# A change to a kernel

A Trainium2 kernel in raw Bass. Each change is traced through the code before it is run; then its result is given, and at the end why.

## The inputs

From the reference program:

~~~python
D_MODEL = 1024
BATCH = 1
SEQ = 512
DEPTH = 1
DEC_BATCH = 8
DEC_SEQ = 8
PAST_LEN = 1024
PAGE_SIZE = 128
SSM_WIDTH = D_MODEL // 2
SSM_GROUP = 16
SSM_GROUPS = SSM_WIDTH // SSM_GROUP
SSM_STATE = 64
N_HEADS = 8
N_KV_HEADS = 2
Q_PER_KV = N_HEADS // N_KV_HEADS
HEAD_DIM = 64
ATTN_WIDTH = N_HEADS * HEAD_DIM
KV_WIDTH = N_KV_HEADS * HEAD_DIM
WINDOW = 128
ROPE_DIM = HEAD_DIM // 4
ROPE_THETA = 500000.0
SPLITS = [SSM_WIDTH, SSM_WIDTH + ATTN_WIDTH, SSM_WIDTH + ATTN_WIDTH + KV_WIDTH,
          SSM_WIDTH + ATTN_WIDTH + 2 * KV_WIDTH, SSM_WIDTH + ATTN_WIDTH + 2 * KV_WIDTH + D_MODEL]
IN_WIDTH = SSM_WIDTH + ATTN_WIDTH + 2 * KV_WIDTH + 2 * D_MODEL
PEER_HEADS = 8
PEER_KEYS = 128
PEER_EXPERTS = PEER_KEYS * PEER_KEYS
PEER_KEY_DIM = 128
PEER_HALF = PEER_KEY_DIM // 2
PEER_TOPK = 16
PEER_BLOCK = 128
ALPHA = (2.0 * DEPTH) ** 0.25
BETA = (8.0 * DEPTH) ** -0.25
LN_EPS = 1e-5
NEG_INF = -1e30
kernel_name = "hybrid_s5_swa_peer_deepnorm_step"
~~~

The reference program's inputs, by name, type and shape:

~~~text
x_prompt: float32 [1, 512, 1024]
x_sample: float32 [8, 8, 1024]
cache_k_win: float32 [1, 8, 128, 2, 64]
cache_v_win: float32 [1, 8, 128, 2, 64]
state_ssm_re: float32 [1, 8, 32, 64]
state_ssm_im: float32 [1, 8, 32, 64]
w_in: float32 [1, 1024, 3328]
b_in: float32 [1, 3328]
ssm_a_re: float32 [1, 32, 64]
ssm_a_im: float32 [1, 32, 64]
ssm_log_dt: float32 [1, 32]
ssm_b_re: float32 [1, 32, 64, 16]
ssm_b_im: float32 [1, 32, 64, 16]
ssm_c_re: float32 [1, 32, 16, 64]
ssm_c_im: float32 [1, 32, 16, 64]
ssm_d: float32 [1, 512]
w_glu: float32 [1, 512, 2048]
b_glu: float32 [1, 2048]
attn_sinks: float32 [1, 8]
w_attn_up: float32 [1, 512, 1024]
w_out: float32 [1, 1024, 1024]
ln1_g: float32 [1, 1024]
ln1_b: float32 [1, 1024]
peer_wq: float32 [1, 1024, 1024]
peer_k1: float32 [1, 8, 128, 64]
peer_k2: float32 [1, 8, 128, 64]
peer_u: float32 [1, 16384, 1024]
peer_v: float32 [1, 16384, 1024]
ln2_g: float32 [1, 1024]
ln2_b: float32 [1, 1024]
~~~

## The kernel

This version passes the check below. Parts that the changes do not touch are left out, as marked.

~~~python
import math
from contextlib import ExitStack
import numpy as np
import concourse.bass as bass
from concourse import mybir
F32, U32 = mybir.dt.float32, mybir.dt.uint32
ALU, ACT = mybir.AluOpType, mybir.ActivationFunctionType
AX = mybir.AxisListType.X
DM, SEQ, NSEQ, STEP, PAST = 1024, 512, 8, 8, 1024
SSM, G, GC, NS = 512, 32, 16, 64
NH, NKV, HD, WIN, ROPE = 8, 2, 64, 128, 16
HP = NH // NKV
NE, KEYS, TOPK, HALF = 16384, 128, 16, 64
TOK = NSEQ * STEP + SEQ
CH = TOK // STEP
GP = G // 2
KT = DM // 128
ALPHA, EPS, NEG = 2.0 ** 0.25, 1e-5, -1e30
TILES = [(0, 64)] + [(64 + 128 * j, 128) for j in range(4)]
GROUPS = [[1, 0], [2, 3, 4]]
COLS = [(0, 192), (192, 384)]
# ... lines 22 to 40 stand in the diff
          ("sinkp", NH), ("sinks", NKV), ("iota", TOPK), ("bqkv", 768)]
SM, _c = {}, 0
for _n, _w in _SMALL:
    SM[_n] = (_c, _c + _w)
    _c += _w
# ... lines 46 to 51 stand in the diff
         ("s", 0, 1), ("gates", 0, 4), ("gates", 0, 5), ("pv", 0, 1), ("gates", 0, 6), ("gates", 0, 7), ("y", 0), ("y", 1), ("ht",)]
    s += [("merge", 0, m) for m in range(8)]
# ... lines 54 to 62 stand in the diff
        mix.append([("pv", j, kv)] + ([("s", *parts[n + 1])] if n + 1 < len(parts) else []))
    for m in range(8):
# ... lines 65 to 103 stand in the diff
        return [(("u", c, m), "A", [("u", m)]) for c in range(2) for m in range(4)]
    if k in ("ut", "uc"):
# ... lines 106 to 132 left out
    if k == "xt":
        return [(("xt", a[0], hf), "A", []) for hf in range(2)]
    if k == "wq":
# ... lines 136 to 142 stand in the diff
    if k == "g":
        return [(("g", *a), "A", [])]
    if k == "tr":
        return [(("tr", *a), "A", [("du", a[0])])]
    if k == "h":
        return [(("h", *a), "A", [])]
    if k == "v":
        sums = [(("va", t, hf), "D", []) for t in DENSE for hf in range(2)] if a[0] == 0 else []
        return sums + [(("v", *a), None, [("dv", a[0])])]
    if k == "fold_sum":
        return [(("po", 0, hf), "D", []) for hf in range(2)]
    return []
class Plan:
    def __init__(self):
        self.items = schedule()
        self.filled, self.drained, self.before, self.bank = {}, {}, {}, {}
        self.passed, self.index, self.pieces, self.stream, self.last_use = {}, {}, [], [], {}
        scores = self.items.index(("sc", ORDER[0], 0))
        scores_read = 0
        last, n, counts, turn, hot_turn, kinds = {}, 0, {"D": 0, "A": 0, "S": 0}, 0, 0, {}
        for at, item in enumerate(self.items):
            kinds[item[0]] = kinds.get(item[0], 0) + 1
            self.index[item] = kinds[item[0]]
            for key, who, pieces in item_jobs(item):
# ... lines 167 to 173 stand in the diff
                    bank = None
# ... lines 175 to 186 stand in the diff
                    self.drained[key] = who, counts[who]
                    self.before[key] = last.get(bank)
                    last[bank] = self.drained[key]
# ... lines 190 to 196 left out
                scores_read += 2
            self.passed[item] = (n, counts["D"], counts["A"], scores_read)
# ... lines 199 to 205 stand in the diff
        def sb(name, shape, dt=F32):
            return ctx.enter_context(nc.sbuf_tensor(name, shape, dt))
        def sem(name):
            return ctx.enter_context(nc.semaphore(name))
        wring = sb("wring", [128, PIECES, 1024])
        small = sb("small", [128, SMC])
        xT = sb("xT", [128, KT, TOK])
        hgT = sb("hgT", [128, 4, TOK])
# ... lines 214 to 229 left out
        def view(at, *dims):
            v = R[:, at:at + math.prod(dims)]
            if len(dims) == 2:
                v = v.rearrange("p (a b) -> p a b", a=dims[0])
            if len(dims) == 3:
                v = v.rearrange("p (a b c) -> p a b c", a=dims[0], b=dims[1])
            if len(dims) == 4:
                v = v.rearrange("p (a b c d) -> p a b c d", a=dims[0], b=dims[1], c=dims[2])
            return v
        ident = s("ident")
# ... lines 240 to 252 left out
        early = hgT[:, :, :].rearrange("p a b -> p (a b)")
# ... lines 254 to 261 left out
        sg = view(11008, 2, 8, 192)
        gateg = [view(2304, 2, 1, 192), view(23936, 2, 3, 384)]
# ... lines 264 to 271 stand in the diff
            return q2P0[:, h, :] if t else hgT[:, h // 2, 64 * (h % 2):64 * (h % 2) + 64]
        ln1, ln2 = view(11008, 2, DM), view(18176, 2, DM)
        x1 = [view(a, DM) for a in (0, 1024, 15104, 16128, 17152)]
        ring_u = [view(5888 + 1024 * i, DM) for i in range(U_RING)]
        ring_v = [view(a, DM) for a in (9984, 20224, 21248, 22272)] + [small[:, SM["h0"][0]:SM["h0"][0] + DM]]
        low_hot = [disc[:, 512 * i:512 * i + 512].rearrange("p (a b) -> p a b", a=HOTS) for i in range(2)]
        high_hot = [view(11776 + 512 * i, HOTS, 128) for i in range(2)]
        turned = [xT[:, 3 * i:3 * i + 3, 0:128] for i in range(2)]
# ... lines 280 to 287 stand in the diff
        eq = view(13056, NH * TOPK // 2, TOPK)
        acc = view(14080, DM)
        scr = view(2048, 256)
        v16, i16f = view(2304, 2, NH, TOPK), view(2560, 2, NH, TOPK)
        top = view(2816, NH, TOPK)
        posf, ef = view(2944, 2, NH * TOPK), view(3200, 2, NH * TOPK)
        gts, gtf = view(3456, 2, 128), view(3712, 64)
        hdot, hact, aact = view(3776, 2, 128), view(4032, 2, 128), view(4288, 2, 128)
        i16 = view(4544, 2, NH, TOPK).bitcast(U32)
        pos = view(4800, NH, TOPK).bitcast(U32)
        pos2 = view(4928, 2, NH * TOPK).bitcast(U32)
        idx, idxf = view(5184, 2, 128).bitcast(U32), view(5440, 64).bitcast(U32)
        bank = [ctx.enter_context(nc.psum_tensor(f"bank{i}", [128, 512], F32)) for i in range(8)]
        filled = sem("bank_filled")
        drained = {"D": sem("bank_drained_by_vector"), "A": sem("bank_drained_by_scalar"), "S": sem("scores_read_by_vector")}
        w_here = [sem(f"weights_in_slot{i}") for i in range(PIECES)]
        small_in, xT_in, caches_in, x_in, ln_in = (sem(n) for n in ("small_in", "xT_in", "caches_in", "x_in", "ln_in"))
        tables_in = sem("ssm_parameters_in")
        xT2_in, x2_in, ln2_in = sem("xT2_in"), sem("x2_in"), sem("ln2_in")
        vstep, astep, pstep = sem("vector_step"), sem("scalar_step"), sem("gpsimd_step")
        tables_ready = sem("ssm_tables_ready")
        toep_zero = sem("toeplitz_zeroed")
        kernel_ready = sem("impulse_response_ready")
        toep_in = sem("toeplitz_placed")
        states_ready, later_states = sem("chunk_states_ready"), sem("later_chunk_states_ready")
        roped = sem("rotary_done")
        scored = sem("scores_masked")
        expd_s = sem("exponentials_ready")
        probs = sem("probabilities_ready")
        sig = sem("gates_ready")
        merged = sem("merged_part_ready")
# ... lines 319 to 321 left out
        idx_s = sem("expert_indices_ready")
# ... lines 323 to 327 left out
        g_u = [sem(f"u_rows_in{i}") for i in range(len(ring_u))]
        g_v = [sem(f"v_rows_in{i}") for i in range(len(ring_v))]
        dots, v_used, v_used_d = sem("u_dot_done"), sem("v_rows_used"), sem("v_rows_used_by_vector")
        act_s, a_s, diag_s = sem("gelu_ready"), sem("activation_ready"), sem("diagonal_ready")
        y_s, y_out = sem("y_tile_ready"), sem("y_stored")
        kv_out, ssm_out, win_out = sem("kv_stored"), sem("ssm_stored"), sem("cached_window_stored")
        block = ctx.enter_context(nc.Block())
        def wait_item(eng, item):
            f, d, a, sc = plan.passed[item]
            eng.wait_ge(filled, f)
            eng.wait_ge(drained["D"], d)
            eng.wait_ge(drained["A"], a)
            if sc:
# ... lines 341 to 356 stand in the diff
            eng.dma_start(gates[g % 2].rearrange("p b c t -> p b (c t)"),
                          gates_out[:, :, GROUP * g:GROUP * g + GROUP, :].rearrange("b p c t -> p b (c t)")).then_inc(g_in[g % 2], 16)
        @block.sync
        def _(sp):
            xv = io["xT"].rearrange("(k p) n -> p k n", p=128)
            sp.dma_start(xT[:, :, 0:192], xv[:, :, 0:192]).then_inc(xT_in, 16)
# ... lines 363 to 370 stand in the diff
                    for t in GROUPS[1]:
                        t0, tn = TILES[t]
# ... lines 373 to 382 stand in the diff
                    load_gates(sp, 1)
                if p[0] == "du" and p[1] >= 2 * GROUP - 3 and (p[1] + 3) % GROUP == 0 and p[1] + 3 < CHUNKS:
                    g = (p[1] + 3) // GROUP
                    sp.wait_ge(dense_s, GROUP * (g - 1))
                    load_gates(sp, g)
        @block.gpsimd
        def _(pool):
            nc.gpsimd.memset(Tm[:, :, :], 0.0).then_inc(toep_zero, 1)
            for c, o in (("ckn", "kws"), ("cvn", "vws")):
                pool.dma_start(io[o][:, 0:WIN - STEP, :], io[c][:, STEP:WIN, :]).then_inc(win_out, 16)
            wait_item(pool, ("ut",))
            pool.dma_start(kc, io["kcT"]).then_inc(caches_in, 16)
# ... lines 395 to 423 left out
            nc.gpsimd.tensor_tensor(st1, st1, st2, ALU.add).then_inc(pstep, 1)
            pool.wait_ge(pstep, steps + 4)
            nc.gpsimd.tensor_tensor(fin[:, :, :, 1:1 + NSEQ], st1, Wst[:, :, :, 0:NSEQ], ALU.add).then_inc(later_states, 1)
            pool.wait_ge(later_states, 2)
            pool.dma_start(io["ssm"], fin[:, :, :, :].rearrange("p a b c -> p (a b c)")).then_inc(ssm_out, 16)
            for t in GROUPS[0]:
                t0, tn = TILES[t]
                pool.dma_start(x1[t][0:tn, :], io["x"][t0:t0 + tn, :]).then_inc(x_in, 16)
            wait_item(pool, ("merge", 0, 7))
# ... lines 433 to 455 stand in the diff
                                        bass.IndirectOffsetOnAxis(ind[:, k:k + 1], 0)).then_inc(g_v[q % V_RING], 16)
            for q in range(U_RING):
# ... lines 458 to 466 left out
        def _(pe):
            def enter(key):
                if plan.before[key]:
                    who, n = plan.before[key]
                    pe.wait_ge(drained[who], n)
                return bank[plan.bank[key]]
            def after(key):
# ... lines 474 to 482 stand in the diff
                    pe.wait_ge(xT2_in if c else xT_in, 16)
                    for m in range(4):
# ... lines 485 to 680 left out
            def do_sc(t, i):
# ... lines 682 to 685 left out
                for side in range(2):
                    rows = slice(64 * side, 64 * side + 64)
                    b = enter(("sc", t, side, i))
                    for h in range(4):
                        last = mm(b[0:tn, 128 * h:128 * h + 128], q2T(t, 4 * i + h)[rows], k12[rows, 4 * i + h, :],
                                  start=True, stop=True)
# ... lines 692 to 709 stand in the diff
                last.then_inc(filled, 1)
            def do_g(t, i):
                n = DENSE.index(t) * (128 // HOTS) + i
                pe.wait_ge(low_s, n + 1)
                pe.wait_ge(high_s, HOTS * (n + 1))
# ... lines 715 to 724 left out
                last.then_inc(filled, 1)
            def do_h(c):
# ... lines 727 to 733 stand in the diff
                pe.wait_ge(dense_s, c + 1)
                for j, t in enumerate(DENSE):
                    for hf in range(2):
                        b = enter(("va", t, hf)) if c == 0 else bank[2 * j + hf]
# ... lines 738 to 751 stand in the diff
        @block.vector
        def _(dve):
            V = nc.vector
            steps = [0]
            def step(ins):
                steps[0] += 1
                ins.then_inc(vstep, 1)
                dve.wait_ge(vstep, steps[0])
            def drain(key, ins):
                who, n = plan.drained[key]
                ins.then_inc(drained[who], 1)
                dve.wait_ge(drained[who], n)
# ... lines 764 to 944 left out
            def do_merge(g, m):
# ... lines 946 to 949 left out
                gt, q = gateg[g][:, m % 2, :, :], partg[g]
# ... lines 951 to 972 left out
            def do_wo(t):
# ... lines 974 to 976 left out
                for hf in range(2):
                    b = full(("wo", t, hf))
                    half = slice(512 * hf, 512 * hf + 512)
                    drain(("wo", t, hf), V.scalar_tensor_tensor(out=x1[t][0:tn, half], in0=x1[t][0:tn, half], scalar=ALPHA,
                                                                in1=b[0:tn, :], op0=ALU.mult, op1=ALU.add))
# ... lines 982 to 986 left out
                    drain(("wq", g, h), V.tensor_copy(q2B[h], b[:, 0:COLS[g][1]]))
            def top_keys(t, h):
                tn = TILES[t][1]
                for side in range(2):
                    b = full(("sc", t, side, h // 4))
                    sc = b[0:tn, 128 * (h % 4):128 * (h % 4) + 128]
                    va, vb = v16[0:tn, side, h, 0:8], v16[0:tn, side, h, 8:16]
# ... lines 994 to 998 left out
                    drain(("sc", t, side, h // 4), ins) if h % 4 == 3 else step(ins)
# ... lines 1000 to 1007 left out
                step(V.match_replace(out=rest, in_to_replace=top[0:tn, h, 0:8], in_values=cd, imm_value=-3.0e38))
# ... lines 1009 to 1022 stand in the diff
                step(V.tensor_scalar(pos2[0:tn, 0, half], p64, 4, None, ALU.logical_shift_right))
# ... lines 1024 to 1026 left out
                for side in range(2):
# ... lines 1028 to 1031 left out
                                         [tn, NH // 2, TOPK, TOPK]), ALU.mult))
                    step(V.tensor_reduce(ef[0:tn, side, half], eq[0:tn], AX, ALU.add))
# ... lines 1034 to 1040 stand in the diff
                step(V.reciprocal(rs, sm))
                V.tensor_tensor(gt, gt, rs.unsqueeze(2).broadcast_to([tn, NH // 2, TOPK]), ALU.mult).then_inc(idx_s, 1)
                dve.wait_ge(idx_s, 2 * n + part + 1)
            def do_top(t, h):
# ... lines 1045 to 1065 stand in the diff
                if q % STEP_SLOTS == GATE_LAG % STEP_SLOTS and 0 <= q - GATE_LAG < NQ:
                    gated((q - GATE_LAG) // STEP_SLOTS)
                if q == 128:
# ... lines 1069 to 1084 stand in the diff
                if n >= 2:
                    dve.wait_ge(filled, plan.filled[("g", DENSE[(n - 2) * HOTS // 128], (n - 2) % (128 // HOTS))])
                high, gate = turned[t % 2][:, 0, :], turned[t % 2][:, 2, :]
                for k in range(HOTS):
                    at = HOTS * i + k
                    V.tensor_scalar(high_hot[n % 2][:, k, :], iota, high[:, at:at + 1], gate[:, at:at + 1], ALU.is_equal, ALU.mult).then_inc(high_s, 1)
            def do_h(c):
# ... lines 1092 to 1095 left out
                dve.wait_ge(drained["A"], plan.drained[("h", c)][1])
                of = lambda x: x.rearrange("p (b t) -> p b t", t=BLOCK)
                V.tensor_tensor(of(A[c % 2]), of(hg[c % 2]), gates[g % 2][:, :, c % GROUP, :], ALU.mult).then_inc(dense_s, 1)
# ... lines 1099 to 1118 stand in the diff
        @block.scalar
        def _(act):
            S = nc.scalar
            steps = [0]
            def step(ins):
                steps[0] += 1
                ins.then_inc(astep, 1)
                act.wait_ge(astep, steps[0])
            def drain(key, ins):
                who, n = plan.drained[key]
                ins.then_inc(drained["A"], 1)
                act.wait_ge(drained["A"], n)
# ... lines 1131 to 1250 left out
            def do_xt(t):
                t0, tn = TILES[t]
                for hf in range(2):
                    b = full(("xt", t, hf))
                    drain(("xt", t, hf), copy(xT[:, 4 * hf:4 * hf + 4, t0:t0 + tn], b[:, :].rearrange("p (k n) -> p k n", k=4)[:, :, 0:tn]))
            def do_wq(g, h):
                if h % 2 == 0 or g == 0:
                    if h == 0:
                        wait_item(act, ("wo", GROUPS[g][-1]))
                    b = full(("wq", g, h))
                    if g == 0:
# ... lines 1262 to 1274 stand in the diff
                act.dma_start(gtf[64:128, :], gts[0:64, n % 2, 64:128]).then_inc(fold_in, 16)
                act.dma_start(x1[0][64:128, :], x1[0][0:64, :]).then_inc(fold_in, 16)
            def do_slot(q):
# ... lines 1278 to 1292 stand in the diff
                    wait_item(act, ("wq", 0, 7))
                if t - 2 in DENSE:
                    act.wait_ge(filled, plan.filled[("g", t - 2, 128 // HOTS - 1)])
                drain(("gt", t), copy(turned[t % 2], b[:, 0:384].rearrange("p (a n) -> p a n", a=3)))
            def low_hots(t, i):
                n = DENSE.index(t) * (128 // HOTS) + i
                if n >= 2:
                    act.wait_ge(filled, plan.filled[("g", DENSE[(n - 2) * HOTS // 128], (n - 2) % (128 // HOTS))])
# ... lines 1301 to 1305 left out
            def do_g(t, i):
# ... lines 1307 to 1311 left out
                blk, part = divmod(HOTS * n, BLOCK)
# ... lines 1313 to 1315 left out
                drain(("g", t, i), copy(stage[blk % 2].rearrange("p c t -> p t c")[:, part:part + HOTS, :], b[:, :].rearrange("p (t c) -> p t c", t=HOTS)))
                if part + HOTS == BLOCK:
                    act.dma_start(gates_out[blk], stage[blk % 2]).then_inc(g_out[blk % 2], 16)
            def do_tr(c, hf):
                b = full(("tr", c, hf))
                drain(("tr", c, hf), copy(UT[c % 2][:, 4 * hf:4 * hf + 4, :], b[:, :].rearrange("p (k n) -> p k n", k=4)))
            def do_h(c):
                if c >= 2:
                    act.wait_ge(dense_s, c - 1)
                b = full(("h", c))
                drain(("h", c), S.activation(hg[c % 2], b[:, 0:DT], ACT.Gelu))
# ... lines 1327 to 1333 stand in the diff
                    "wo": do_wo, "xt": do_xt, "wq": do_wq, "choose": do_choose, "fold": do_fold, "slot": do_slot, "gt": do_gt, "g": do_g,
                    "tr": do_tr, "h": do_h, "final": do_final}
# ... lines 1336 to 1342 left out
def packed_inputs(I):
# ... lines 1344 to 1347 left out
    wu, wq, wkv, wgs, wga = np.split(w_in, [512, 1024, 1280, 2304], axis=1)
    bu, bq, bkv, bgs, bga = np.split(b_in, [512, 1024, 1280, 2304])
    wq = wq.reshape(DM, NH, HD)[:, order].reshape(DM, 512)
    bq = bq.reshape(NH, HD)[order].reshape(512)
    kmaj = lambda w: w.reshape(-1, 128, w.shape[1]).transpose(1, 0, 2)
    wu, wq, wkv, wgs, wga = (kmaj(w) for w in (wu, wq, wkv, wgs, wga))
    glu, up = kmaj(f("w_glu")), kmaj(f("w_attn_up").reshape(NH, HD, DM)[order].reshape(512, DM))
    wo, wpq = kmaj(f("w_out")), kmaj(f("peer_wq"))
# ... lines 1356 to 1370 left out
    for t, (t0, tn) in enumerate(TILES):
# ... lines 1372 to 1376 left out
    for hf in range(2):
# ... lines 1378 to 1387 left out
    parts = {
        "ident": np.eye(128, dtype=np.float32), "fold": np.tile(np.eye(64, dtype=np.float32), (2, 1)),
# ... lines 1390 to 1408 left out
def kernel(**inputs):
# ... lines 1410 to 1412 left out
    arrays, io = {}, {}
    for name, a in packed_inputs(inputs).items():
        arrays["in_" + name] = a
        io[name] = nc.dram_tensor("in_" + name, a.shape, mybir.dt.from_np(a.dtype), kind="ExternalInput").ap()
    for name, shape in OUTS.items():
        io[name] = nc.dram_tensor("out_" + name, shape, F32, kind="ExternalOutput").ap()
# ... lines 1419 to 1425 left out
~~~

## The check

Each version is built for the chip and then run in the instruction-level simulator with its race detector on. The run must end, and the outputs must be finite and agree with the reference within bounds. A version can fail by a data race, a semaphore race, a deadlock, NaN or inf, wrong values, a read of memory that it has not written, or a refusal by the build. The simulator fills memory that was never written with NaN and refuses most reads of bytes that still belong to an earlier tile. The race detector takes semaphore waits and drains, with what follows from them, as order. Queue order serves between TensorE's matmuls and transposes, except in the row-tile case below; on another engine it does not order a compute instruction's write after an earlier compute instruction's read, whatever the distance. It also counts as data races, when nothing orders them, two engines on one PSUM bank and 32-partition quadrant, reads included; two matmuls from different row tiles of one tiling mode into one bank and quadrant; and two Pool instructions in which different Q7 cores both read or both write the same 16 partitions, the cores being counted from each operand's start partition. A wait on an engine's compute instruction covers its earlier compute instructions. Most reads of SBUF or PSUM bytes last written under another tensor's name are refused, padding included.

## Change 1, to the kernel above

~~~diff
--- before.py
+++ after.py
@@ -22,19 +22,21 @@
 FIRST = 24
 ORDER = [1, 0, 2, 3, 4]
 PIECES = 8
-DENSE = [2, 3, 4]
-DT = 128 * len(DENSE)
+GATHER, DENSE = [1, 0, 2], [3, 4]
+SELECT = [1, 3, 4, 0, 2]
+DT, D0 = 128 * len(DENSE), 320
 CHUNKS = NE // 128
-NQ = 128 + 64
-N_PE = 88
+SLOT_BASE = {1: 0, 0: 128, 2: 192}
+NQ = 128 + 64 + 128
 STEP_SLOTS = 4
 ACT_LAG, GATE_LAG, DIAG_LAG, ADD_LAG = 5, 6, 7, 8
 V_LAG = 4
-PRE = N_PE + ADD_LAG
-TOPS_AT = (9, 10, 12, 14, 16, 18, 20, 22, 24, 25)
 DIAGS = 8
 HOTS, BLOCK, GROUP = 4, 32, 8
 U_RING, V_RING = 4, 5
+TABLE_SLOTS = [1, 3, 5, 7]
+SPAN = {"qkv": 11, "turn": 2, "s": 8, "pv": 3, "gates": 10, "merge": 8, "wo": 14, "xt": 1, "wq": 5, "sc": 1, "top": 5, "choose": 9,
+        "gt": 1, "g": 2, "fold": 1}
 _SMALL = [("bu", 4), ("ident", 128), ("fold", 64), ("are", GP), ("aim", GP), ("ldt", GP), ("bb", 2 * GP * GC),
           ("cc", 2 * GP * GC), ("k12", NH * KEYS), ("maskp", 2 * WIN),
           ("h0", 2 * GP * NSEQ), ("dskip", G * GC), ("masks", 2 * (WIN + 64)), ("rope", 5 * ROPE), ("bgs", 8), ("bga", 8), ("bglu", 16),
@@ -46,6 +48,10 @@
 SMC = _c
 def n_slots(t):
     return 64 if t == 0 else 128
+def tile_of(q):
+    return 1 if q < 128 else 0 if q < 192 else 2
+def weighed_by_vector(q):
+    return q >= 96 + 32 or (q < 96 and q % 2 == 1)
 def schedule():
     s = [("tables",), ("u",), ("ut",), ("uc",), ("qkv", 0), ("qkv", 1), ("turn", 0), ("turn", 1), ("wt",), ("k",), ("ws",),
          ("rec",), ("ss",), ("gates", 0, 0), ("gates", 0, 1), ("pvs",), ("s", 0, 0), ("gates", 0, 2), ("gates", 0, 3), ("pv", 0, 0),
@@ -54,9 +60,12 @@
     s += [("wo", 1), ("wo", 0), ("xt", 1), ("xt", 0)] + [("wq", 0, h) for h in range(4)] + [("sc", 1, 0)]
     s += [("wq", 0, h) for h in range(4, 8)]
     s += [("top", 1, h) for h in range(4)] + [("sc", 1, 1), ("choose", 1, 0)]
+    def selection(t):
+        return [[("sc", t, 0), ("sc", t, 1), ("top", t, 0)] if t > 2 else [("sc", t, 0), ("top", t, 0)]] + \
+            [[("top", t, h)] for h in (1, 2, 3)] + [[("choose", t, 0)]] + \
+            [([] if t > 2 or h > 4 else [("sc", t, 1)]) + [("top", t, h)] for h in range(4, 8)] + \
+            [[("choose", t, 1)] + ([("gt", t)] if t in DENSE else [("fold",)] if t == 0 else [])]
     first = [[("top", 1, h)] for h in range(4, 8)] + [[("choose", 1, 1)]]
-    tops = [[("sc", 0, 0), ("top", 0, 0)]] + [[("top", 0, h)] for h in (1, 2, 3)] + [[("choose", 0, 0)], [("sc", 0, 1), ("top", 0, 4)]]
-    tops += [[("top", 0, h)] for h in (5, 6, 7)] + [[("choose", 0, 1), ("fold",)]]
     mix = [[("qkv", 2)], [("qkv", 3)], [("qkv", 4)], [("turn", 2), ("turn", 3), ("turn", 4), ("s", 1, 0)]]
     parts = [(j, kv) for j in range(1, 4) for kv in range(2)]
     for n, (j, kv) in enumerate(parts):
@@ -65,39 +74,45 @@
         mix += [[("gates", 1, m)], [("merge", 1, m)]]
     mix += [[("wo", 2)], [("wo", 3), ("xt", 2)], [("wo", 4), ("xt", 3)], [("xt", 4), ("wq", 1, 0)]]
     mix += [[("wq", 1, h)] for h in range(1, 8)]
-    mix = [(first.pop(0) if first else []) + entry + (tops.pop(0) if n in TOPS_AT else []) for n, entry in enumerate(mix)]
-    assert not tops and not first
+    mix = [(first.pop(0) if first else []) + entry for entry in mix]
     hots = []
-    for t in DENSE:
-        some = [[("sc", t, 0), ("sc", t, 1), ("top", t, 0)]] + [[("top", t, h)] for h in (1, 2, 3)] + [[("choose", t, 0)]]
-        some += [[("top", t, h)] for h in range(4, 8)] + [[("choose", t, 1), ("gt", t)]]
+    for t in [*DENSE, 0]:
+        some = selection(t)
         for n, entry in enumerate(some):
-            entry += hots[:len(hots) // (len(some) - n)]
-            hots = hots[len(hots) // (len(some) - n):]
+            take = -(-len(hots) // (len(some) - n))
+            entry += hots[:take]
+            hots = hots[take:]
         mix += some
-        hots = [("g", t, i) for i in range(128 // HOTS)]
-    mix += [hots[i:i + 4] for i in range(0, len(hots), 4)]
-    q = 0
-    for n, entry in enumerate(mix):
-        while q < PRE and q * len(mix) <= n * PRE:
+        hots = [("g", t, i) for i in range(128 // HOTS)] if t in DENSE else []
+    pre, q, at = 128, 0, 0
+    total = sum(SPAN[item[0]] for entry in mix for item in entry)
+    for entry in mix:
+        while q < pre and q * total <= at * pre:
             s.append(("slot", q))
             q += 1
         s += entry
-    s += [("slot", q) for q in range(q, PRE)] + [("evac",)]
+        at += sum(SPAN[item[0]] for item in entry)
+    s += [("slot", n) for n in range(q, pre)]
     s += [("tr", 0, 0), ("tr", 0, 1), ("tr", 1, 0), ("h", 0), ("tr", 1, 1)]
-    q, end = PRE, NQ + ADD_LAG
+    q, end, late = pre, NQ + ADD_LAG, selection(2)
     for c in range(CHUNKS):
         s += [("tr", c + 2, 0)] if c + 2 < CHUNKS else []
         s += [("h", c + 1)] if c + 1 < CHUNKS else []
-        while q < end and (q - PRE) * (CHUNKS - 4) <= c * (end - PRE):
+        if c % 2 == 0 and c >= 12 and late:
+            s += late.pop(0)
+        while q < end and (q - pre) * (CHUNKS - 6) <= c * (end - pre):
             s.append(("slot", q))
             q += 1
             if q == 128 + ADD_LAG:
-                s.append(("final", 1))
+                s += [("close",), ("final", 1)]
+            if q == 192 + ADD_LAG:
+                s += [("fold_sum",), ("final", 0)]
         s += [("tr", c + 2, 1)] if c + 2 < CHUNKS else []
         s.append(("v", c))
-    assert q == end
-    return s + [("fold_sum",)] + [("final", t) for t in DENSE] + [("final", 0)]
+        if q == end and ("final", 2) not in s:
+            s.append(("final", 2))
+    assert q == end and not late
+    return s + [("final", t) for t in DENSE]
 def item_jobs(item):
     k, a, ad = item[0], item[1:], "AD"
     if k == "u":
@@ -136,7 +151,7 @@
         return [(("wq", *a), ad[a[1] % 2] if a[0] else "A", [(a[0], "wq", a[1])])]
     if k == "sc":
         return [(("sc", a[0], side, a[1]), "S", []) for side in range(2)]
-    if k == "evac":
+    if k == "close":
         return [(("po", 1, hf), "D", []) for hf in range(2)]
     if k == "gt":
         return [(("gt", *a), "A", [])]
@@ -167,7 +182,7 @@
                 if key[0] == "po":
                     bank = 6 + key[2]
                 elif key[0] in ("tr", "h"):
-                    bank = 7 if key[0] == "tr" else 6
+                    bank = 5 if key[0] == "tr" else 4
                 elif key[0] == "va":
                     bank = 2 * DENSE.index(key[1]) + key[2]
                 elif key[0] == "v":
@@ -175,12 +190,12 @@
                 elif key[0] in ("gt", "g"):
                     bank, hot_turn = hot_turn % 2, hot_turn + 1
                 elif key[0] == "sc":
-                    bank = key[2] + (4 if key[3] == 0 or key[1] < 2 else 2)
+                    bank = key[2] + {1: 4, 0: 2, 2: 6}.get(key[1], 4 - 2 * key[3])
                 elif at < scores:
                     bank, turn = turn % 8, turn + 1
                 else:
                     bank, turn = turn % 4, turn + 1
-                n += key[0] != "va" and key[:2] != ("po", 1)
+                n += key[0] != "va"
                 self.filled[key], self.bank[key] = n, bank
                 if who:
                     counts[who] += 1
@@ -199,7 +214,12 @@
 def hybrid_step(nc, io):
     plan = Plan()
     pieces = plan.pieces + plan.stream
-    piece_no = {p: i for i, p in enumerate(pieces)}
+    slot_of, nth_of, before_in_slot, holds = {}, {}, {}, {}
+    for i, p in enumerate(pieces):
+        slot = i % PIECES if i < len(plan.pieces) else TABLE_SLOTS[(i - len(plan.pieces)) % len(TABLE_SLOTS)]
+        slot_of[p], before_in_slot[p] = slot, holds.get(slot)
+        nth_of[p] = nth_of[holds[slot]] + 1 if slot in holds else 1
+        holds[slot] = p
     gates_out = nc.dram_tensor("gates_by_chunk", (DT // BLOCK, 128, CHUNKS, BLOCK), F32, kind="Internal").ap()
     ctx = ExitStack()
     with ctx:
@@ -264,8 +284,7 @@
         partg = [view(2688, 2, 192), view(30848, 2, 384)]
         mTg = [view(23296, KT, 192), view(27776, KT, 384)]
         q2P0 = view(23296, NH, WIN)
-        q2B = [hgT[:, :, :].rearrange("p a b -> p (a b)")[:, DT * h:DT * h + DT] for h in range(6)] + \
-              [view(11008 + DT * h, DT) for h in range(2)]
+        q2B = [view(31488, 384)] + [wring[:, 2 * ((h - 1) // 2), 384 * ((h - 1) % 2):384 * ((h - 1) % 2) + 384] for h in range(1, NH)]
         def q2T(t, h):
             if t > 1:
                 return q2B[h][:, rel(t):rel(t) + TILES[t][1]]
@@ -280,8 +299,8 @@
         stage = [view(23296 + 4096 * i, CHUNKS, BLOCK) for i in range(2)]
         iota, gd = view(5632, 128), view(5504, 128)
         UT = [view(11008 + 1024 * i, KT, 128) for i in range(2)]
-        hg = [early[:, DT * i:DT * i + DT] for i in range(2)]
-        A = [early[:, 2 * DT + DT * i:2 * DT + DT * i + DT] for i in range(2)]
+        hg = [hgT[:, i, 192:192 + DT] for i in range(2)]
+        A = [hgT[:, 2 + i, 192:192 + DT] for i in range(2)]
         gates = [view(23296 + GROUP * DT * i, DT // BLOCK, GROUP, BLOCK) for i in range(2)]
         diag = small[:, SM["bb"][0]:SM["cc"][1]].rearrange("p (a b) -> p a b", a=DIAGS)
         cand = view(13056, TOPK, TOPK)
@@ -341,16 +360,15 @@
                 eng.wait_ge(drained["S"], sc)
         def group(t):
             return int(t > 1)
+        def set_of(t):
+            return GATHER.index(t) % 2
         def gates_of(t):
-            return gd if t in DENSE else gts[:, ORDER.index(t), :]
+            return gd if t in DENSE else gts[:, set_of(t), :]
         def rel(t):
             return TILES[t][0] - COLS[group(t)][0]
-        slot_base = {1: 0, 0: 128}
-        on_dve = [q >= N_PE for q in range(NQ)]
-        by_pe = [min(q + 1, N_PE) for q in range(NQ)]
-        by_dve = [max(q + 1 - N_PE, 0) for q in range(NQ)]
-        def tile_of(q):
-            return 1 if q < 128 else 0
+        on_dve = [weighed_by_vector(q) for q in range(NQ)]
+        by_dve = [sum(on_dve[:q + 1]) for q in range(NQ)]
+        by_pe = [q + 1 - by_dve[q] for q in range(NQ)]
         def wait_v_used(eng, q):
             eng.wait_ge(v_used_d if on_dve[q] else v_used, by_dve[q] if on_dve[q] else by_pe[q])
         def load_gates(eng, g):
@@ -363,8 +381,8 @@
             for i, p in enumerate(pieces):
                 if i == 1:
                     sp.dma_start(xT[:, :, 192:TOK], xv[:, :, 192:TOK]).then_inc(xT2_in, 16)
-                if i >= PIECES:
-                    sp.wait_ge(filled, plan.filled[plan.last_use[pieces[i - PIECES]]])
+                if before_in_slot[p]:
+                    sp.wait_ge(filled, plan.filled[plan.last_use[before_in_slot[p]]])
                 if p == (1, "wo", 0):
                     wait_item(sp, ("ht",))
                     sp.dma_start(ln2, io["lnp"].rearrange("p (a b) -> p a b", a=4)[:, 2:4, :]).then_inc(ln2_in, 16)
@@ -373,10 +391,10 @@
                         sp.dma_start(x1[t][0:tn, :], io["x"][t0:t0 + tn, :]).then_inc(x2_in, 16)
                 if p[0] in ("du", "dv"):
                     c = p[1]
-                    sp.dma_start(wring[:, i % PIECES, :], io["pu" if p[0] == "du" else "pv"][128 * c:128 * c + 128, :]).then_inc(w_here[i % PIECES], 16)
+                    sp.dma_start(wring[:, slot_of[p], :], io["pu" if p[0] == "du" else "pv"][128 * c:128 * c + 128, :]).then_inc(w_here[slot_of[p]], 16)
                 else:
-                    sp.dma_start(wring[:, i % PIECES, :], io["w"][i]).then_inc(w_here[i % PIECES], 16)
-                if i == len(plan.pieces) + PIECES - 1:
+                    sp.dma_start(wring[:, slot_of[p], :], io["w"][i]).then_inc(w_here[slot_of[p]], 16)
+                if i == len(plan.pieces) + len(TABLE_SLOTS) - 1:
                     for k in range(2):
                         sp.wait_ge(g_out[k], 16 * (DT // BLOCK // 2))
                     load_gates(sp, 0)
@@ -433,23 +451,20 @@
             pool.dma_start(ln1, io["lnp"].rearrange("p (a b) -> p a b", a=4)[:, 0:2, :]).then_inc(ln_in, 16)
             wait_item(pool, ("ht",))
             def place(q):
-                n, t = ORDER.index(tile_of(q)), tile_of(q)
-                k = q - slot_base[t]
-                return k, idxf if t == 0 else idx[:, n, :], n
+                t = tile_of(q)
+                return q - SLOT_BASE[t], idxf if t == 0 else idx[:, set_of(t), :]
             def u_row(q):
-                k, ind, n = place(q)
+                k, ind = place(q)
                 if q == 128:
                     pool.wait_ge(fold_in, 16 * 5)
-                if k == 0:
-                    pool.wait_ge(idx_s, 2 * n + 1 + n)
-                if q == 64:
-                    pool.wait_ge(idx_s, 2)
+                elif k == 0 or k == 64:
+                    pool.wait_ge(idx_s, 2 * SELECT.index(tile_of(q)) + (2 if k else 1))
                 if q >= U_RING:
                     pool.wait_ge(dots, q - U_RING + 1)
                 pool.indirect_dma_start(ring_u[q % U_RING], None, io["pu"],
                                         bass.IndirectOffsetOnAxis(ind[:, k:k + 1], 0)).then_inc(g_u[q % U_RING], 16)
             def v_row(q):
-                k, ind, n = place(q)
+                k, ind = place(q)
                 if q >= V_RING:
                     wait_v_used(pool, q - V_RING)
                 pool.indirect_dma_start(ring_v[q % V_RING], None, io["pv"],
@@ -474,9 +489,8 @@
                 who, n = plan.drained[key]
                 pe.wait_ge(drained[who], n)
             def arrived(*p):
-                i = piece_no[p]
-                pe.wait_ge(w_here[i % PIECES], 16 * (i // PIECES + 1))
-                return wring[:, i % PIECES, :]
+                pe.wait_ge(w_here[slot_of[p]], 16 * nth_of[p])
+                return wring[:, slot_of[p], :]
             mm, tr = nc.tensor.matmul, nc.tensor.transpose
             def do_u():
                 for c, (c0, cn) in enumerate(COLS):
@@ -692,18 +706,23 @@
                     last.then_inc(filled, 1)
             def do_slot(q):
                 j = q - ADD_LAG
-                if not 0 <= j < N_PE:
+                if not 0 <= j < NQ or on_dve[j]:
                     return
                 if j == 0:
                     enter(("po", 1, 0)), enter(("po", 1, 1))
-                pe.wait_ge(diag_s, j + 1)
+                d = by_pe[j] - 1
+                pe.wait_ge(diag_s, d + 1)
                 pe.wait_ge(g_v[j % V_RING], 16 * (j // V_RING + 1))
                 for hf in range(2):
-                    last = mm(bank[6 + hf][:, :], diag[:, j % DIAGS, :], ring_v[j % V_RING][:, 512 * hf:512 * hf + 512],
-                              start=j == 0, stop=j == N_PE - 1)
+                    last = mm(bank[6 + hf][:, :], diag[:, d % DIAGS, :], ring_v[j % V_RING][:, 512 * hf:512 * hf + 512],
+                              start=d == 0, stop=False)
                 last.then_inc(v_used, 1)
+            def do_close():
+                pe.wait_ge(v_used_d, by_dve[127])
+                for hf in range(2):
+                    mm(bank[6 + hf][:, :], ident, acc[:, 512 * hf:512 * hf + 512], start=False, stop=True).then_inc(filled, 1)
             def do_gt(t):
-                pe.wait_ge(idx_s, 2 * ORDER.index(t) + 2)
+                pe.wait_ge(idx_s, 2 * SELECT.index(t) + 2)
                 b = enter(("gt", t))
                 for i, of in enumerate((ef[:, 0, :], ef[:, 1, :], gd)):
                     last = tr(b[:, 128 * i:128 * i + 128], of, ident)
@@ -727,7 +746,7 @@
                 b = enter(("h", c))
                 after(("tr", c, 1))
                 for k in range(KT):
-                    last = mm(b[:, 0:DT], UT[c % 2][:, k, :], xT[:, k, COLS[1][0]:TOK], start=k == 0, stop=k == KT - 1)
+                    last = mm(b[:, 0:DT], UT[c % 2][:, k, :], xT[:, k, D0:TOK], start=k == 0, stop=k == KT - 1)
                 last.then_inc(filled, 1)
             def do_v(c):
                 w = arrived("dv", c)
@@ -738,14 +757,14 @@
                         last = mm(b[:, :], A[c % 2][:, 128 * j:128 * j + 128], w[:, 512 * hf:512 * hf + 512], start=c == 0, stop=c == CHUNKS - 1)
                 last.then_inc(filled, 1)
             def do_fold_sum():
-                pe.wait_ge(v_used_d, by_dve[NQ - 1])
+                pe.wait_ge(v_used_d, by_dve[191])
                 for hf in range(2):
                     b = enter(("po", 0, hf))
                     mm(b[0:64, :], s("fold"), acc[:, 512 * hf:512 * hf + 512], start=True, stop=True).then_inc(filled, 1)
             here = {"u": do_u, "ut": do_ut, "uc": do_uc, "wt": do_wt, "k": do_k, "ws": do_ws, "y": do_y, "ht": do_ht, "qkv": do_qkv,
                     "turn": do_turn, "ss": do_ss, "pvs": do_pvs, "s": do_s, "pv": do_pv, "gates": do_gates, "merge": do_merge,
                     "wo": do_wo, "xt": do_xt, "wq": do_wq, "sc": do_sc, "slot": do_slot, "gt": do_gt, "g": do_g, "tr": do_tr, "h": do_h,
-                    "v": do_v, "fold_sum": do_fold_sum}
+                    "v": do_v, "close": do_close, "fold_sum": do_fold_sum}
             for item in plan.items:
                 if item[0] in here:
                     here[item[0]](*item[1:])
@@ -1009,14 +1028,14 @@
                 step(V.max(out=top[0:tn, h, 8:16], in_=rest))
                 step(V.max_index(out=pos[0:tn, h, 8:16], in_max=top[0:tn, h, 8:16], in_values=rest))
             def do_choose(t, part):
-                n, tn = ORDER.index(t), TILES[t][1]
+                n, tn = SELECT.index(t), TILES[t][1]
                 heads, half = slice(4 * part, 4 * part + 4), slice(64 * part, 64 * part + 64)
                 if t == DENSE[0] and part == 0:
                     step(V.scalar_tensor_tensor(out=iota.rearrange("p (a b) -> p a b", a=8),
                                                 in0=s("iota")[:, 0:8].unsqueeze(2).broadcast_to([128, 8, TOPK]), scalar=float(TOPK),
                                                 in1=s("iota").unsqueeze(1).broadcast_to([128, 8, TOPK]), op0=ALU.mult, op1=ALU.add))
-                if t > DENSE[0] and part == 0:
-                    dve.wait_ge(filled, plan.filled[("gt", t - 1)])
+                if n and SELECT[n - 1] in DENSE and part == 0:
+                    dve.wait_ge(filled, plan.filled[("gt", SELECT[n - 1])])
                 gt = gates_of(t)[0:tn, half].rearrange("p (h k) -> p h k", h=NH // 2)
                 p64 = pos[0:tn, heads].rearrange("p h k -> p (h k)")
                 V.tensor_tensor(gt, top[0:tn, heads], top[0:tn, heads, 0:1].broadcast_to([tn, NH // 2, TOPK]), ALU.subtract).then_inc(sc_s, 1)
@@ -1034,7 +1053,7 @@
                 if t not in DENSE:
                     step(V.scalar_tensor_tensor(out=ef[0:tn, 0, half], in0=ef[0:tn, 0, half], scalar=float(KEYS), in1=ef[0:tn, 1, half],
                                                 op0=ALU.mult, op1=ALU.add))
-                    step(V.tensor_copy(idx[0:tn, n, half], ef[0:tn, 0, half]))
+                    step(V.tensor_copy(idx[0:tn, set_of(t), half], ef[0:tn, 0, half]))
                 dve.wait_ge(sce_s, 2 * n + part + 1)
                 sm, rs = stat[0:tn, 20:24], stat[0:tn, 28:32]
                 step(V.tensor_reduce(sm, gt, AX, ALU.add))
@@ -1045,21 +1064,25 @@
                 top_keys(t, h)
             def gated(c):
                 t = tile_of(STEP_SLOTS * c)
-                n, k = ORDER.index(t), STEP_SLOTS * c - slot_base[t]
-                gt = gtf if t == 0 else gts[:, 0, :]
+                n, k = set_of(t), STEP_SLOTS * c - SLOT_BASE[t]
+                gt = gtf if t == 0 else gts[:, n, :]
                 dve.wait_ge(act_s, c + 1)
                 k = slice(k, k + STEP_SLOTS)
                 V.tensor_tensor(aact[:, n, k], hact[:, n, k], gt[:, k], ALU.mult).then_inc(a_s, 1)
             def add_row(q):
                 t = tile_of(q)
-                n, k = ORDER.index(t), q - slot_base[t]
+                n, k = set_of(t), q - SLOT_BASE[t]
                 dve.wait_ge(a_s, q // STEP_SLOTS + 1)
                 dve.wait_ge(g_v[q % V_RING], 16 * (q // V_RING + 1))
-                if k == 0:
+                if by_dve[q] > 1:
+                    dve.wait_ge(v_used_d, by_dve[q] - 1)
+                if q == SLOT_BASE[t] or by_dve[q] == 1:
+                    if t == 0:
+                        dve.wait_ge(filled, plan.filled[("po", 1, 1)])
+                    if t == 2:
+                        dve.wait_ge(filled, plan.filled[("po", 0, 1)])
                     V.tensor_scalar(acc, ring_v[q % V_RING], aact[:, n, k:k + 1], None, ALU.mult).then_inc(v_used_d, 1)
                 else:
-                    if by_dve[q] > 1:
-                        dve.wait_ge(v_used_d, by_dve[q] - 1)
                     V.scalar_tensor_tensor(out=acc, in0=ring_v[q % V_RING], scalar=aact[:, n, k:k + 1], in1=acc,
                                            op0=ALU.mult, op1=ALU.add).then_inc(v_used_d, 1)
             def do_slot(q):
@@ -1069,16 +1092,12 @@
                     dve.wait_ge(fold_in, 16 * 5)
                 if q < NQ:
                     t = tile_of(q)
-                    n, k = ORDER.index(t), q - slot_base[t]
+                    n, k = set_of(t), q - SLOT_BASE[t]
                     dve.wait_ge(g_u[q % U_RING], 16 * (q // U_RING + 1))
                     V.tensor_tensor_reduce(out=ring_u[q % U_RING], in0=ring_u[q % U_RING], in1=x1[t], scale=1.0, scalar=0.0,
                                            op0=ALU.mult, op1=ALU.add, accum_out=hdot[:, n, k:k + 1]).then_inc(dots, 1)
-                if N_PE <= q - ADD_LAG < NQ:
+                if 0 <= q - ADD_LAG < NQ and on_dve[q - ADD_LAG]:
                     add_row(q - ADD_LAG)
-            def do_evac():
-                dve.wait_ge(v_used, N_PE)
-                for hf in range(2):
-                    drain(("po", 1, hf), V.tensor_copy(acc[:, 512 * hf:512 * hf + 512], bank[6 + hf][:, :]))
             def do_g(t, i):
                 n = DENSE.index(t) * (128 // HOTS) + i
                 dve.wait_ge(drained["A"], plan.drained[("gt", t)][1])
@@ -1099,20 +1118,20 @@
             def do_final(t):
                 tn = TILES[t][1]
                 dve.wait_ge(ln2_in, 16)
-                if t == 1:
-                    dve.wait_ge(v_used_d, by_dve[127])
-                    step(V.scalar_tensor_tensor(out=x1[1], in0=x1[1], scalar=ALPHA, in1=acc, op0=ALU.mult, op1=ALU.add))
+                if t == 2:
+                    dve.wait_ge(v_used_d, by_dve[NQ - 1])
+                    step(V.scalar_tensor_tensor(out=x1[t], in0=x1[t], scalar=ALPHA, in1=acc, op0=ALU.mult, op1=ALU.add))
                 else:
                     for hf in range(2):
                         half = slice(512 * hf, 512 * hf + 512)
-                        key = ("va", t, hf) if t else ("po", 0, hf)
-                        dve.wait_ge(filled, plan.filled[key if t == 0 else ("v", CHUNKS - 1)])
+                        key = ("va", t, hf) if t in DENSE else ("po", t, hf)
+                        dve.wait_ge(filled, plan.filled[("v", CHUNKS - 1) if t in DENSE else key])
                         drain(key, V.scalar_tensor_tensor(out=x1[t][0:tn, half], in0=x1[t][0:tn, half], scalar=ALPHA,
                                                           in1=bank[plan.bank[key]][0:tn, :], op0=ALU.mult, op1=ALU.add))
                 layer_norm(x1[t][0:tn, :], x1[t][0:tn, :], tn, ln2).then_inc(y_s, 1)
             here = {"tables": do_tables, "wt": do_wt, "k": do_k, "ws": do_ws, "rec": do_rec, "qkv": do_qkv, "ss": do_ss, "pvs": do_pvs,
                     "s": do_s, "pv": do_pv, "merge": do_merge, "wo": do_wo, "wq": do_wq, "top": do_top, "choose": do_choose,
-                    "slot": do_slot, "evac": do_evac, "g": do_g, "h": do_h, "final": do_final}
+                    "slot": do_slot, "g": do_g, "h": do_h, "final": do_final}
             for item in plan.items:
                 if item[0] in here:
                     here[item[0]](*item[1:])
@@ -1262,13 +1281,13 @@
                         step(copy(q2T(0, h), b[:, 0:64]))
                     drain(("wq", g, h), copy(q2B[h] if g else q2T(1, h), b[:, 0:COLS[g][1]] if g else b[:, 64:192]))
             def do_choose(t, part):
-                n, tn = ORDER.index(t), TILES[t][1]
+                n, tn = SELECT.index(t), TILES[t][1]
                 half = slice(64 * part, 64 * part + 64)
                 act.wait_ge(sc_s, 2 * n + part + 1)
                 S.activation(gates_of(t)[0:tn, half], gates_of(t)[0:tn, half], ACT.Exp).then_inc(sce_s, 1)
             def do_fold():
-                n = ORDER.index(0)
-                act.wait_ge(idx_s, 2 * n + 2)
+                n = set_of(0)
+                act.wait_ge(idx_s, 2 * SELECT.index(0) + 2)
                 act.dma_start(idxf[0:64, :], idx[0:64, n % 2, 0:64]).then_inc(fold_in, 16)
                 act.dma_start(idxf[64:128, :], idx[0:64, n % 2, 64:128]).then_inc(fold_in, 16)
                 act.dma_start(gtf[0:64, :], gts[0:64, n % 2, 0:64]).then_inc(fold_in, 16)
@@ -1278,15 +1297,16 @@
                 j = q - ACT_LAG
                 if j % STEP_SLOTS == 0 and 0 <= j < NQ:
                     t = tile_of(j)
-                    n, k = ORDER.index(t), slice(j - slot_base[t], j - slot_base[t] + STEP_SLOTS)
+                    n, k = set_of(t), slice(j - SLOT_BASE[t], j - SLOT_BASE[t] + STEP_SLOTS)
                     act.wait_ge(dots, j + STEP_SLOTS)
                     S.activation(hact[:, n, k], hdot[:, n, k], ACT.Gelu).then_inc(act_s, 1)
                 j = q - DIAG_LAG
-                if 0 <= j < N_PE:
+                if 0 <= j < NQ and not on_dve[j]:
+                    d = by_pe[j] - 1
                     act.wait_ge(a_s, j // STEP_SLOTS + 1)
-                    if j >= DIAGS:
-                        act.wait_ge(v_used, j - DIAGS + 1)
-                    S.activation(diag[:, j % DIAGS, :], ident, ACT.Copy, scale=aact[:, 0, j:j + 1]).then_inc(diag_s, 1)
+                    if d >= DIAGS:
+                        act.wait_ge(v_used, d - DIAGS + 1)
+                    S.activation(diag[:, d % DIAGS, :], ident, ACT.Copy, scale=aact[:, set_of(tile_of(j)), j:j + 1]).then_inc(diag_s, 1)
             def do_gt(t):
                 b = full(("gt", t))
                 if t == DENSE[0]:
@@ -1327,7 +1347,7 @@
             def do_final(t):
                 t0, tn = TILES[t]
                 deviation(tn)
-                act.wait_ge(y_s, [1, *DENSE, 0].index(t) + 1)
+                act.wait_ge(y_s, [1, 0, 2, *DENSE].index(t) + 1)
                 act.dma_start(io["y"][t0:t0 + tn, :], x1[t][0:tn, :]).then_inc(y_out, 16)
             here = {"tables": do_tables, "u": do_u, "ut": do_ut, "uc": do_uc, "wt": do_wt, "k": do_k, "ws": do_ws, "y": do_y, "ht": do_ht,
                     "turn": do_turn, "ss": do_ss, "pvs": do_pvs, "s": do_s, "pv": do_pv, "gates": do_gates, "merge": do_merge,
~~~

### Trace

1. The diff, in order.
 - Constants: DENSE becomes [3, 4], GATHER [1, 0, 2], SELECT [1, 3, 4, 0, 2], DT 256, NQ 320; N_PE, PRE and TOPS_AT go.
 - schedule: selections for 3, 4, 0 in the mix, tile 2's selection ("late") inside the chunk loop, "close" replaces "evac", finals move.
 - Plan: tr in bank 5, h in bank 4, sc banks per tile; ("po",1) now counts in filled.
 - Weight slots: the stream uses slots 1, 3, 5, 7 only.
 - Buffers: q2B moves to view(31488) and wring slots 0, 2, 4, 6; hg and A move into hgT columns 192 to 447.
 - Gather: by_pe/by_dve from weighed_by_vector; idx_s by SELECT; diag by d; acc merged into PSUM by an identity matmul; finals reordered.

2. Split of rows. weighed_by_vector: q<96 odd gives 48 rows on VectorE; 96 to 127 go to TensorE; q>=128 is all VectorE. So by_dve[127]=48, by_pe[127]=80, by_dve[191]=112, by_dve[319]=240. TensorE starts at j=0 with start=True (d=0); the last is d=79. do_close follows at q=136 reached, so slot 135 (j=127) is already issued. It waits v_used_d>=48, then adds ident times acc with stop=True. Bits are set by start on each bank, so the add accumulates. filled rises twice, matching two po keys now counted in n. Closes.

3. acc reuse. Is acc overwritten by tile 0 while close reads it? Tile 0's first row q=128 comes from slot 136, by_dve[128]=49. In add_row, q==SLOT_BASE[0]=128, t==0: waits filled for ("po",1,1), the second close matmul. TensorE order makes both complete. VectorE's slot 136 comes after close in the items. For TensorE, close follows slot 135 and needs only by_dve[127]. Does VectorE emit final(1) first, which waits for filled of po 1? It does, and that is satisfied. Tile 2: q=192 waits po(0,1), fold_sum issued when q=200 and waiting by_dve[191]=112. Slot 199 yields j=191. Closes. First row: q=1, by_dve[1]=1, writes acc by tensor_scalar; q==SLOT_BASE[1]=0 is not on VectorE. Closes.

4. acc beyond. acc = view(14080,1024) spans 14080 to 15103. UT spans 11008 to 13055; eq and cand at 13056, eq being 64*16=1024 wide, to 14079. x1[1..] at 1024; x1[2] 15104. acc's first write is now at slot 9, early in the mix rather than after it. What lies in view 14080 earlier? sg = view(11008, 2, 8, 192) is 3072 long, 11008 to 14079. So acc is clear of sg. ln1 11008 to 13055. high_hot 11776 to 12799. The region 14080 to 15103 was used by acc formerly only from evac on, after the mix. Other views in that range sit in omitted lines; not determined.

5. high_hot against UT. tr 0 comes after all g of tile 4, as hots for t=4 are spread in tile 0's selection and exhausted: ten entries, take=ceil(32/10), all consumed at the last. UT drain by ScalarE at 11008 overlaps high_hot 11776 to 12799 read by TensorE in g. The ScalarE drain of the last g waited filled, and g matmuls precede. Closes. But late selection of tile 2 runs with UT live: eq and cand at 13056 are past UT. scr at 2048, v16 2304 and so on are low. Stats fine.

6. turned and xT. turned = xT[:, 3i:3i+3, 0:128], columns 0 to 127 of tokens; D0=320 is tile 3's start (64+256), so h reads columns 320 to 575. Tile 2's columns unaffected. DT 256 fits hg.

7. hgT. hg and A use hgT columns 192 to 447, in planes 0 to 3. q2T(0,h) and q2T(1,h): tile 0 uses hgT[:, h//2, 64*(h%2):+64], columns 0 to 127; tile 1 uses q2P0. Selection of tile 0 precedes the chunks. `early` region (hgT flattened) holds other phases; the first h follows. gelu write at columns 192+: who last read? q2B formerly lived in hgT; now not. Attention readers are finished before wo. The drain full(h) follows filled chain. Closes.

8. q2B in wring. q2B[h], h=1..7: slot 2*((h-1)//2), so slots 0,0,2,2,4,4,6, columns to 768. Written by wq(1,h) drains, by ScalarE or VectorE. Which pieces occupy slots 0, 2, 4, 6 then? plan.pieces are dealt i%8, the wq group 1 pieces last. Key pieces are [(1,"wq",h)], h=0..7: eight consecutive pieces if they are the last. If len(plan.pieces)%8==r, (1,"wq",h) is in slot (r+h)%8. With r=0, piece (1,"wq",h) is in slot h. q2B[1] goes to slot 0, whose piece (1,wq,0) was consumed. q2B[2] slot 0. q2B[3] goes to slot 2 whose piece wq,2 is consumed before wq 3. q2B[4] slot 2; q2B[5], [6] slot 4, piece wq 4 consumed; q2B[7] slot 6, piece wq 6 consumed. q2B[0] at 31488. The pattern fits r=0 exactly.

9. Is r=0? Most piece list lengths come from omitted jobs. Old code used stream slot i%PIECES likewise. Pieces counted: u 4, then qkv, gates, merge, wo and wq, per group. The new layout is consistent with r=0, and TABLE_SLOTS odd after it. Is the drain of q2B[1] ordered after wq(1,0)'s matmul? Filling wq(1,1) follows on TensorE and the drain waits filled. Closes. Is the DMA write of slot 0 seen by the drain writer? The matmul waited w_here. Closes.

10. Stream in slots 1,3,5,7. before_in_slot for the first du piece is the last piece in slot 1, (1,wq,1); waits filled of its last use. w_here count uses nth_of. Each wait is 16*nth; the next DMA to that slot is held by last use. Closes. Order of stream: tr c and v c pieces; four slots hold du 0, du 1, dv 0, du 2 or so. At chunk c: tr(c+2,0) uses du(c+2), v(c) uses dv(c). last_use of du is tr(c,1). Stream order by first use: du0, du1, du2, dv0, du3, dv1. The fifth, du3, waits du0's last use tr(0,1), done. Always progressing. load_gates at i==len+3 is dv0, after g_out waits: fine, since du0 to du2 are enough for tr. At du c, `p[1] >= 2*GROUP-3`: du 13 loads group 2, waiting dense_s 8. du13 is tr in chunk 11, v(7) gives dense_s 8. Does SP block du13 before? The load follows du13, waiting on dense_s>=8, h(7), long past. But dv11 is then queued after. Closes.

11. 31488 and partg. view(31488,384): partg[1] = view(30848, 2, 384) spans 30848 to 31615, overlapping by 128. Written by wq(1,0) after merges 1 complete and wo(4). Closes. stage at 23296 and 27392 plus 4096 = 31488: CHUNKS*BLOCK is 4096, so stage[1] spans 27392 to 31487. Clear. gates: GROUP*DT=2048, from 23296 to 27391. But q2B for tile 2 lives until the late sc, in view(31488) and wring even slots, untouched by the stream. Closes. q2P0 at 23296 is tile 1's, and mTg as before.

12. PSUM with tile 2. sc(2,0) and sc(2,1) use banks 6+side. po(1), po(0) also occupy 6 and 7. Late starts at c=12. Pre is 128, slots 128 to 327 spread over c to 122: q-128<=c*200/122. At c=12, q about 148, so close (q=136) is past, po(1) drained by final(1): at c about 5. Late entries: nine or ten at c=12,14,...: selection(2) has 10 entries, c=12 to 30. sc(2,0) at 12, sc(2,1) at c=22 (entry 5, h=4; also... the condition `t > 2 or h > 4` gives sc only at h=4). fold_sum at q=200: (200-129)*122/200, c about 43. sc last read c=28. Order in enter via before[key]=last[bank]. Closes. Tile 2 indices at choose by c=30; u_row(192) is at slot 188, c about 37. u_row 192 waits idx_s 2*4+1=9, then 10. Closes.

13. sc banks for other tiles: tile 1 in 4,5; tile 0 in 2,3; tiles 3,4: 4-2*key[3], so 4,5 and 2,3. va uses 0 to 3, h 4, tr 5. In the mix, general items use turn%4, banks 0 to 3, sharing with sc tile 3's 2,3; `before` guards each. gt/g in banks 0,1. At v(0), enter va waits drained. Does h on bank 4 wait for the sc read? before covers it as "S".

14. idx sets. set_of: 1→0, 0→1, 2→0. hdot, aact and idx set 0 reused by tile 2. idx[:,0] rewritten at c=20 while u and v indirect DMAs of tile 1 must be done: v_row 127 read at slot 135 is consumed by c=12; VectorE final(1) waited filled close, after v_used. Pool's DMA read index is then complete. gts set 0: gated of tile 1 done on VectorE; the ScalarE Exp rewrites after sc_s. aact set 0 read by ScalarE diag: gated writes of q=192 follow close. Closes. gd: choose(0) waits gt(4); choose after tile 3 waits gt(3). For tile 4, SELECT[n-1]=3, yes; for 0, 4, yes; gts then used but ef shared. ef for tile 2 after fold reads only idx. Closes.

15. final order: y_s [1,0,2,3,4]; final(2) appended in the first chunk with q==end, then finals 3, 4. x1[2] is tile 2's, loaded whole. layer_norm uses stat and `deviation`, interleaved with late choose's stat on VectorE and ScalarE in item order. xt 2 was made as before. The riskiest access is q2B's writes into slots 0, 2, 4, 6, closed by w_here and the filled chain; acc's early region (step 4) stays partly unseen. Every printed line closes, and a pass is the forecast.

Verdict before the run: it passes the check (chance of passing: 66 in 100).

### Result

The version deadlocked.

~~~text
DeadlockException: Deadlock detected!
simulate(): machine quiescent with 6 timeline(s) still parked — deadlock:
  Core 0: DVE waits for an instruction of its own.
  Core 0: DVE is stuck at I-13713 (EventSemaphore, just before kernel.py:1129): bank_drained_by_vector (Sem101) is 98 and must be >= 102. DVE I-13714 (TensorScalarPtr, kernel.py:1129) would add 1, but comes 1 instruction after this wait, on the same engine; 6 more instructions would add to it.
  Core 0: SP is stuck at I-302 (DMACopy, kernel.py:394): bank_filled (Sem100) is 360 and must be >= 363. PE I-6854 (Matmult, kernel.py:743) would add 1, but comes 4 instructions after I-6850, where PE is stuck; 488 more instructions would add to it.
  Core 0: PL is stuck at I-2267 (RegisterMove, just before kernel.py:464): u_dot_done (Sem159) is 136 and must be >= 137. DVE I-19033 (ISA, kernel.py:1097) would add 1, but comes 11 instructions after I-13713, where DVE is stuck; 183 more instructions would add to it.
  Core 0: PE is stuck at I-6850 (EventSemaphore, just before kernel.py:743): bank_drained_by_scalar (Sem102) is 238 and must be >= 239. ACT I-17495 (Activation, kernel.py:1154) would add 1, but comes 2 instructions after I-17491, where ACT is stuck; 361 more instructions would add to it.
  Core 0: ACT is stuck at I-17491 (Activation, kernel.py:1267): variance_ready (Sem136) is 5 and must be >= 6. DVE I-13722 (TensorScalarPtr, kernel.py:986) would add 1, but comes 5 instructions after I-13713, where DVE is stuck; 4 more instructions would add to it.
~~~

## Trying a fix

DVE, in do_final(1), has made the drain of ("po", 1, 0) and waits for its count: bank_drained_by_vector is 98, the plan wants 102. The gap is four. item_jobs hands the four "va" jobs (tiles 3 and 4, two halves) to ("v", 0), so Plan numbers them 98 to 101, ahead of "po". VectorE drains them last, in the finals of DENSE. Moving tile 1's drain from "evac", before the chunks, to "close" and ("final", 1) inside them set this off; tile 0's pair, moved ahead of the DENSE finals, has the same slip. PL, SP, PE and ACT wait behind DVE. Plan must count in drain order: both "po" pairs, then "va". Attaching the sums to the last "v" item does that for both, and leaves do_v's bank entry at chunk 0.

~~~diff
--- before.py
+++ after.py
@@ -163,5 +163,5 @@
         return [(("h", *a), "A", [])]
     if k == "v":
-        sums = [(("va", t, hf), "D", []) for t in DENSE for hf in range(2)] if a[0] == 0 else []
+        sums = [(("va", t, hf), "D", []) for t in DENSE for hf in range(2)] if a[0] == CHUNKS - 1 else []
         return sums + [(("v", *a), None, [("dv", a[0])])]
     if k == "fold_sum":
~~~

The counts become 98, 99 for tile 1, 100, 101 for tile 0 and 102 to 105 for tiles 3 and 4, the order of the finals. Nothing takes banks 0 to 3 between ("v", 0) and the last chunk, so "before" of each "va" stays the same, and "va" never counted in filled. The risk is a second fault hidden so far: acc's early writes over an unprinted view, or tile 2's late selection. A pass is more likely than not. Chance of passing: 73 in 100.

The patched version passed the check.

The run confirms the numbering: with the "va" keys counted at the last "v" item, the version passes, though the patched version was not run on a chip. The patch cures the fault and adds no wait, so it gives up neither overlap nor any part of the change.

## Why change 1 failed

The rule that decides the case comes from the code and the message: an engine must not wait in its own stream for increments that it issues only later. Before the change the order of items protected these lines, since `evac` came before `("v", 0)` and the dense finals before `("final", 0)`. A chip would hang too (not run); the Trainium skill's page on debugging hangs lists unsatisfiable semaphore waits as a usual cause.

The trace in hindsight. Step 2 checked that close "rises" `filled` twice, but never the drain side. Step 3 then said of final(1) that its wait on `filled` for po 1 "is satisfied"; that is true, but the step did not look at the drain wait that follows. Step 12 took "po(1) drained by final(1)" as done, which is false: it assumed that the drain's number matches VectorE's execution order. Step 15 checked the new final order against `y_s`, but not against the drain numbers, so its closing line that every printed line closes was false.

Three printed places showed it: the condition `a[0] == 0` in `sums`; `self.drained[key] = who, counts[who]`, which numbers a key at the item that lists it; and `drain`, which waits on that number straight after its own increment.

A smaller slip stands in step 10: `dense_s` is raised by VectorE's `do_h`, not by v(7).

To carry over. When a change moves drains in a kernel whose plan numbers a drain's semaphore increment at the item that lists its key, replay the draining engine's own order and check that each planned number equals the count at that drain, for keys drained long after their filling item above all.
